# Reordering of the vector engine's gate/up evacuation steps around the Strassen product loop of the FFN

A Trainium2 kernel in raw Bass, reviewed for correctness before it was run.

## The reference

~~~python
import jax
import jax.numpy as jnp
from jax import lax
import numpy as np
D_MODEL = 1024
BATCH = 1
SEQ = 512
DEPTH = 2
DEC_BATCH = 8
DEC_SEQ = 4
PAST_LEN = 2048
PAGE_SIZE = 128
N_AB_LAYERS = (DEPTH + 1) // 2
N_C_LAYERS = DEPTH // 2
A_HEADS = 8
A_HEAD_DIM = 64
A_WIDTH = A_HEADS * A_HEAD_DIM
Q_BLOCK = 128
B_WIDTH = D_MODEL // 2
B_CONV = 3
AB_IN_WIDTH = 3 * A_WIDTH + A_HEADS + 3 * B_WIDTH
AB_OUT_WIDTH = A_WIDTH + B_WIDTH
C_HEADS = 8
C_KEY_DIM = 128
C_VAL_DIM = 128
C_QK_WIDTH = C_HEADS * C_KEY_DIM
C_V_WIDTH = C_HEADS * C_VAL_DIM
C_CONV = 4
C_CONV_WIDTH = 2 * C_QK_WIDTH + C_V_WIDTH
C_IN_WIDTH = C_CONV_WIDTH + C_V_WIDTH + 2 * C_HEADS
C_CHUNK = 64
D_FF = 2816
NORM_EPS = 1e-6
DT_MIN = 1e-3
DT_MAX = 1e-1
kernel_name = 'fox_shortconv_gdn_macaron_decode_step'
def rmsnorm(x, g):
    xf = x.astype(jnp.float32)
    y = xf * lax.rsqrt(jnp.mean(xf * xf, axis=-1, keepdims=True) + NORM_EPS)
    return (y * g.astype(jnp.float32)).astype(x.dtype)
def l2norm(x):
    xf = x.astype(jnp.float32)
    return xf * lax.rsqrt(jnp.sum(xf * xf, axis=-1, keepdims=True) + NORM_EPS)
def swiglu(x, w_gate, w_up, w_down):
    return (jax.nn.silu(x @ w_gate) * (x @ w_up)) @ w_down
def causal_depthwise_conv(u, buf, w):
    width = w.shape[0]
    length = u.shape[1]
    ext = jnp.concatenate([buf.astype(u.dtype), u], axis=1)
    out = ext[:, 0:length] * w[0]
    for j in range(1, width):
        out = out + ext[:, j:j + length] * w[j]
    return out, ext[:, length:]
def gather_pages(pool, layer, page_table):
    g = pool[layer, page_table]
    return g.reshape((g.shape[0], g.shape[1] * g.shape[2]) + g.shape[3:])
def fox_attention(q, k, v, logf, q_offset):
    bsz, lq, h, d = q.shape
    lk = k.shape[1]
    c_k = jnp.cumsum(logf.astype(jnp.float32), axis=1).transpose(0, 2, 1)
    qb = min(Q_BLOCK, lq)
    nb = lq // qb
    scale = d ** -0.5
    q_blocks = q.reshape(bsz, nb, qb, h, d).transpose(1, 0, 2, 3, 4)
    pos_blocks = (q_offset + jnp.arange(lq)).reshape(nb, qb)
    key_pos = jnp.arange(lk)
    def block(args):
        q_blk, q_pos = args
        s = jnp.einsum('bqhd,bkhd->bhqk', q_blk, k).astype(jnp.float32) * scale
        c_q = jnp.take(c_k, q_pos, axis=2)
        s = s + c_q[..., :, None] - c_k[..., None, :]
        s = jnp.where(key_pos[None, :] <= q_pos[:, None], s, -jnp.inf)
        p = jax.nn.softmax(s, axis=-1).astype(v.dtype)
        return jnp.einsum('bhqk,bkhd->bqhd', p, v)
    o = lax.map(block, (q_blocks, pos_blocks))
    return o.transpose(1, 0, 2, 3, 4).reshape(bsz, lq, h, d)
def gated_delta_rule(q, k, v, g, beta, s0):
    bsz, length, h, dk = q.shape
    dv = v.shape[-1]
    cs = min(C_CHUNK, length)
    pad = (-length) % cs
    if pad:
        pw = ((0, 0), (0, pad), (0, 0), (0, 0))
        q = jnp.pad(q, pw)
        k = jnp.pad(k, pw)
        v = jnp.pad(v, pw)
        g = jnp.pad(g, pw[:3])
        beta = jnp.pad(beta, pw[:3])
    n = (length + pad) // cs
    def chunks(t):
        t = t.reshape((bsz, n, cs) + t.shape[2:])
        return jnp.moveaxis(t, 3, 2).swapaxes(0, 1)
    qc, kc, vc, gc, bc = chunks(q), chunks(k), chunks(v), chunks(g), chunks(beta)
    G = jnp.cumsum(gc, axis=-1)
    incl = jnp.tril(jnp.ones((cs, cs), dtype=bool))
    strict = jnp.tril(jnp.ones((cs, cs), dtype=bool), -1)
    diff = G[..., :, None] - G[..., None, :]
    decay = jnp.where(incl, jnp.exp(jnp.where(incl, diff, 0.0)), 0.0)
    kk = jnp.einsum('nbhtd,nbhsd->nbhts', kc, kc)
    a_mat = jnp.where(strict, bc[..., :, None] * kk * decay, 0.0) + jnp.eye(cs, dtype=jnp.float32)
    w_v = lax.linalg.triangular_solve(a_mat, bc[..., None] * vc, left_side=True, lower=True, unit_diagonal=True)
    w_k = lax.linalg.triangular_solve(a_mat, (bc * jnp.exp(G))[..., None] * kc, left_side=True, lower=True, unit_diagonal=True)
    p = jnp.einsum('nbhtd,nbhsd->nbhts', qc, kc) * decay
    q_dec = jnp.exp(G)[..., None] * qc
    k_dec = jnp.exp(G[..., -1:] - G)[..., None] * kc
    g_last = jnp.exp(G[..., -1])
    def step(s, xs):
        w_v_c, w_k_c, p_c, q_dec_c, k_dec_c, gl = xs
        u = w_v_c - jnp.einsum('bhtk,bhvk->bhtv', w_k_c, s)
        o = jnp.einsum('bhtk,bhvk->bhtv', q_dec_c, s) + jnp.einsum('bhts,bhsv->bhtv', p_c, u)
        s = gl[..., None, None] * s + jnp.einsum('bhtv,bhtk->bhvk', u, k_dec_c)
        return s, o
    s_final, o = lax.scan(step, s0, (w_v, w_k, p, q_dec, k_dec, g_last))
    o = jnp.moveaxis(o.swapaxes(0, 1), 2, 3).reshape(bsz, n * cs, h, dv)[:, :length]
    return o, s_final
def mixer_ab(h, w_in, b_f, conv_w, w_out, past_kvf, conv_buf):
    bsz, length, _ = h.shape
    proj = h @ w_in
    splits = [A_WIDTH, 2 * A_WIDTH, 3 * A_WIDTH, 3 * A_WIDTH + A_HEADS,
              3 * A_WIDTH + A_HEADS + B_WIDTH, 3 * A_WIDTH + A_HEADS + 2 * B_WIDTH]
    q, k, v, f_pre, gate_b, gate_c, u = jnp.split(proj, splits, axis=-1)
    q = q.reshape(bsz, length, A_HEADS, A_HEAD_DIM)
    k = k.reshape(bsz, length, A_HEADS, A_HEAD_DIM)
    v = v.reshape(bsz, length, A_HEADS, A_HEAD_DIM)
    logf = jax.nn.log_sigmoid(f_pre.astype(jnp.float32) + b_f.astype(jnp.float32))
    if past_kvf is None:
        k_all, v_all, logf_all, q_offset = k, v, logf, 0
    else:
        k_past, v_past, logf_past = past_kvf
        k_all = jnp.concatenate([k_past, k], axis=1)
        v_all = jnp.concatenate([v_past, v], axis=1)
        logf_all = jnp.concatenate([logf_past.astype(jnp.float32), logf], axis=1)
        q_offset = k_past.shape[1]
    o_a = fox_attention(q, k_all, v_all, logf_all, q_offset).reshape(bsz, length, A_WIDTH)
    y_conv, new_buf = causal_depthwise_conv(gate_c * u, conv_buf, conv_w)
    o_b = gate_b * y_conv
    out = jnp.concatenate([o_a, o_b.astype(o_a.dtype)], axis=-1) @ w_out
    return out, (k, v, logf, new_buf)
def mixer_c(h, w_in, conv_w, a_log, dt_bias, norm_w, w_out, conv_buf, s0):
    bsz, length, _ = h.shape
    proj = h @ w_in
    qkv, z, b_pre, a_pre = jnp.split(proj, [C_CONV_WIDTH, C_CONV_WIDTH + C_V_WIDTH, C_CONV_WIDTH + C_V_WIDTH + C_HEADS], axis=-1)
    qkv_c, new_buf = causal_depthwise_conv(qkv, conv_buf, conv_w)
    qkv_c = jax.nn.silu(qkv_c)
    q, k, v = jnp.split(qkv_c, [C_QK_WIDTH, 2 * C_QK_WIDTH], axis=-1)
    q = l2norm(q.reshape(bsz, length, C_HEADS, C_KEY_DIM)) * (C_KEY_DIM ** -0.5)
    k = l2norm(k.reshape(bsz, length, C_HEADS, C_KEY_DIM))
    v = v.reshape(bsz, length, C_HEADS, C_VAL_DIM).astype(jnp.float32)
    beta = jax.nn.sigmoid(b_pre.astype(jnp.float32))
    g = -jnp.exp(a_log.astype(jnp.float32)) * jax.nn.softplus(a_pre.astype(jnp.float32) + dt_bias.astype(jnp.float32))
    o, s_new = gated_delta_rule(q, k, v, g, beta, s0.astype(jnp.float32))
    o = rmsnorm(o, norm_w) * jax.nn.silu(z.reshape(bsz, length, C_HEADS, C_VAL_DIM).astype(jnp.float32))
    out = o.reshape(bsz, length, C_V_WIDTH).astype(h.dtype) @ w_out
    return out, (new_buf, s_new)
def run_trunk(x, past, norm_g, ffn_w_gate, ffn_w_up, ffn_w_down,
              ab_w_in, ab_b_f, ab_conv_w, ab_w_out,
              c_w_in, c_conv_w, c_a_log, c_dt_bias, c_norm_w, c_w_out):
    bsz = x.shape[0]
    ab_states, c_states = [], []
    for layer in range(DEPTH):
        gains = norm_g[layer]
        hdn = rmsnorm(x, gains[0])
        x = x + 0.5 * rmsnorm(swiglu(hdn, ffn_w_gate[layer, 0], ffn_w_up[layer, 0], ffn_w_down[layer, 0]), gains[1])
        hdn = rmsnorm(x, gains[2])
        i = layer // 2
        if layer % 2 == 0:
            if past is None:
                kvf = None
                buf = jnp.zeros((bsz, B_CONV - 1, B_WIDTH), x.dtype)
            else:
                cache_a_k, cache_a_v, cache_a_logf, page_table, state_b_conv, _, _ = past
                kvf = (gather_pages(cache_a_k, i, page_table),
                       gather_pages(cache_a_v, i, page_table),
                       gather_pages(cache_a_logf, i, page_table))
                buf = state_b_conv[i]
            mix, st = mixer_ab(hdn, ab_w_in[i], ab_b_f[i], ab_conv_w[i], ab_w_out[i], kvf, buf)
            ab_states.append(st)
        else:
            if past is None:
                buf = jnp.zeros((bsz, C_CONV - 1, C_CONV_WIDTH), x.dtype)
                s0 = jnp.zeros((bsz, C_HEADS, C_VAL_DIM, C_KEY_DIM), jnp.float32)
            else:
                _, _, _, _, _, state_c_conv, state_c_S = past
                buf = state_c_conv[i]
                s0 = state_c_S[i]
            mix, st = mixer_c(hdn, c_w_in[i], c_conv_w[i], c_a_log[i], c_dt_bias[i], c_norm_w[i], c_w_out[i], buf, s0)
            c_states.append(st)
        x = x + rmsnorm(mix, gains[3])
        hdn = rmsnorm(x, gains[4])
        x = x + 0.5 * rmsnorm(swiglu(hdn, ffn_w_gate[layer, 1], ffn_w_up[layer, 1], ffn_w_down[layer, 1]), gains[5])
    ab_new = [jnp.stack(t) for t in zip(*ab_states)]
    c_new = [jnp.stack(t) for t in zip(*c_states)]
    return x, ab_new, c_new
def setup_inputs(seed: int = 0) -> dict:
    key = jax.random.key(seed)
    ks = jax.random.split(key, 24)
    f32 = jnp.float32
    n_pages = PAST_LEN // PAGE_SIZE
    n_used = DEC_BATCH * n_pages
    n_phys = n_used + max(1, n_used // 4)
    def nrm(k, shape, scale):
        return jax.random.normal(k, shape, f32) * scale
    logf_shape = (N_AB_LAYERS, n_phys, PAGE_SIZE, A_HEADS)
    dt = jnp.exp(jax.random.uniform(ks[21], (N_C_LAYERS, C_HEADS), f32, float(np.log(DT_MIN)), float(np.log(DT_MAX))))
    return {
        'x_prompt': nrm(ks[0], (BATCH, SEQ, D_MODEL), 1.0),
        'x_sample': nrm(ks[1], (DEC_BATCH, DEC_SEQ, D_MODEL), 1.0),
        'cache_a_k': nrm(ks[2], (N_AB_LAYERS, n_phys, PAGE_SIZE, A_HEADS, A_HEAD_DIM), 1.0),
        'cache_a_v': nrm(ks[3], (N_AB_LAYERS, n_phys, PAGE_SIZE, A_HEADS, A_HEAD_DIM), 1.0),
        'cache_a_logf': jax.nn.log_sigmoid(jax.random.uniform(ks[4], logf_shape, f32, 1.0, 5.0) + nrm(ks[5], logf_shape, 0.5)),
        'page_table': jax.random.permutation(ks[6], n_phys)[:n_used].reshape(DEC_BATCH, n_pages).astype(jnp.int32),
        'state_b_conv': nrm(ks[7], (N_AB_LAYERS, DEC_BATCH, B_CONV - 1, B_WIDTH), 1.0),
        'state_c_conv': nrm(ks[8], (N_C_LAYERS, DEC_BATCH, C_CONV - 1, C_CONV_WIDTH), 1.0),
        'state_c_S': nrm(ks[9], (N_C_LAYERS, DEC_BATCH, C_HEADS, C_VAL_DIM, C_KEY_DIM), 0.1),
        'norm_g': 1.0 + nrm(ks[10], (DEPTH, 6, D_MODEL), 0.05),
        'ffn_w_gate': nrm(ks[11], (DEPTH, 2, D_MODEL, D_FF), D_MODEL ** -0.5),
        'ffn_w_up': nrm(ks[12], (DEPTH, 2, D_MODEL, D_FF), D_MODEL ** -0.5),
        'ffn_w_down': nrm(ks[13], (DEPTH, 2, D_FF, D_MODEL), D_FF ** -0.5),
        'ab_w_in': nrm(ks[14], (N_AB_LAYERS, D_MODEL, AB_IN_WIDTH), D_MODEL ** -0.5),
        'ab_b_f': jax.random.uniform(ks[15], (N_AB_LAYERS, A_HEADS), f32, 1.0, 5.0),
        'ab_conv_w': nrm(ks[16], (N_AB_LAYERS, B_CONV, B_WIDTH), B_CONV ** -0.5),
        'ab_w_out': nrm(ks[17], (N_AB_LAYERS, AB_OUT_WIDTH, D_MODEL), AB_OUT_WIDTH ** -0.5),
        'c_w_in': nrm(ks[18], (N_C_LAYERS, D_MODEL, C_IN_WIDTH), D_MODEL ** -0.5),
        'c_conv_w': nrm(ks[19], (N_C_LAYERS, C_CONV, C_CONV_WIDTH), C_CONV ** -0.5),
        'c_a_log': jnp.log(jax.random.uniform(ks[20], (N_C_LAYERS, C_HEADS), f32, 1.0, 16.0)),
        'c_dt_bias': dt + jnp.log(-jnp.expm1(-dt)),
        'c_norm_w': 1.0 + nrm(ks[22], (N_C_LAYERS, C_VAL_DIM), 0.05),
        'c_w_out': nrm(ks[23], (N_C_LAYERS, C_V_WIDTH, D_MODEL), C_V_WIDTH ** -0.5),
    }
def reference(x_prompt, x_sample, cache_a_k, cache_a_v, cache_a_logf, page_table,
              state_b_conv, state_c_conv, state_c_S,
              norm_g, ffn_w_gate, ffn_w_up, ffn_w_down,
              ab_w_in, ab_b_f, ab_conv_w, ab_w_out,
              c_w_in, c_conv_w, c_a_log, c_dt_bias, c_norm_w, c_w_out):
    y_prompt, ab_p, c_p = run_trunk(x_prompt, None, norm_g, ffn_w_gate, ffn_w_up, ffn_w_down,
                                    ab_w_in, ab_b_f, ab_conv_w, ab_w_out,
                                    c_w_in, c_conv_w, c_a_log, c_dt_bias, c_norm_w, c_w_out)
    past = (cache_a_k, cache_a_v, cache_a_logf, page_table, state_b_conv, state_c_conv, state_c_S)
    y_sample, ab_s, c_s = run_trunk(x_sample, past, norm_g, ffn_w_gate, ffn_w_up, ffn_w_down,
                                    ab_w_in, ab_b_f, ab_conv_w, ab_w_out,
                                    c_w_in, c_conv_w, c_a_log, c_dt_bias, c_norm_w, c_w_out)
    a_k_prompt, a_v_prompt, a_logf_prompt, b_conv_prompt = ab_p
    a_k_sample, a_v_sample, a_logf_sample, b_conv_sample = ab_s
    c_conv_prompt, c_S_prompt = c_p
    c_conv_sample, c_S_sample = c_s
    return (y_prompt, y_sample,
            a_k_prompt, a_v_prompt, a_logf_prompt,
            a_k_sample, a_v_sample, a_logf_sample,
            b_conv_prompt, b_conv_sample,
            c_conv_prompt, c_conv_sample,
            c_S_prompt, c_S_sample)
_drawn_inputs = setup_inputs
def setup_inputs(seed=0):
    import zlib
    import numpy as np
    out = dict(_drawn_inputs(seed))
    spreads = {}
    factors = {}
    for name, (base, spread) in spreads.items():
        noise = np.random.default_rng([zlib.crc32(name.encode()), seed]).standard_normal(out[name].shape)
        drawn = base * np.exp(spread * noise) if base else spread * noise
        out[name] = jnp.asarray(drawn.astype(out[name].dtype))
    for name, factor in factors.items():
        out[name] = (out[name] * factor).astype(out[name].dtype)
    return out
~~~

## The kernel before

This version failed with a data race:

~~~text
RaceCondition: Single-core race (core 0)
READ(rstd_rows_61) without proper synchronization with prior op WRITE(rstd_rows_61) which is DVE instruction #94, but this READ is only synchronized with DVE instructions through #91.
Prior Instruction I-28562 : DVE TensorTensor wait:S[ffn_vector]>=34 out=[dt.float32@rstd_rows_61_set+272:[[544, 128], [1, 272]]] in=[dt.float32@rstd_rows_61_set:[[544, 128], [1, 272]], dt.float32@ps_set+1536:[[4096, 128], [1, 272]]] op=AluOpType.add  update:S[ffn_vector]++1
Current Instruction I-28566 : DVE TensorTensor wait:S[unit_done]>=4 out=[dt.float32@scratch_57_set+1632:[[2176, 128], [1, 544]]] in=[dt.float32@ps_set+3072:[[4096, 128], [512, 2], [1, 272]], dt.float32@rstd_rows_61_set:[[544, 128], [1, 544]]] op=AluOpType.mult  update:S[ffn_vector]++1
~~~

Parts that the change does not touch are left out, as marked.

~~~python
from contextlib import ExitStack
import numpy as np
import concourse.bass as bass
from concourse import mybir
from concourse.alu_op_type import AluOpType as ALU
F32 = mybir.dt.float32
F32R = mybir.dt.float32r
I32 = mybir.dt.int32
ACT = mybir.ActivationFunctionType
AX = mybir.AxisListType
P = 128
D_MODEL = 1024
KD = D_MODEL // P
SEQ = 512
DEC_B = 8
DEC_S = 4
NS = DEC_B * DEC_S
T = SEQ + NS
TH = T // 2
PT = SEQ // P
D_FF = 2816
KF = D_FF // P
DEPTH = 2
EPS = 1e-6
def half_of(h):
    return slice(h * TH, (h + 1) * TH)
KU = KF // 2
RAW = 4
MAGIC = 0x5F3759DF
A_HEADS = 8
A_DIM = 64
A_WIDTH = A_HEADS * A_DIM
NP = A_HEADS // 2
PAGE = 128
PAGES = 2048 // PAGE
B_WIDTH = D_MODEL // 2
B_CONV = 3
MB = B_WIDTH // P
NEG = -1e30
TINY = 1e-15
KR = 8
GP = 4
C_HEADS = 8
C_CONV = 4
KH = KD // 2
PROD = 7
RING = 5
HP = KF // 2 - 1
WP = 2 * HP
LATE = 10
PRODUCTS = (("a11", 0), ("s2", 1), ("s1", 3), ("s3", 2), ("a12", 0), ("s4", 3), ("a22", 2))
GH = 4
LEVELS = 7
STAGES = {
# ... lines 55 to 102 left out
PRIMED = 2
PRIMED_SEMS = ("o_decode_ready", "y_accumulated", "conv_ready", "conv_acc")
SUBLAYERS = [("ffn", 0, 0), ("ab", 0, 0), ("ffn", 0, 1), ("ffn", 1, 0), ("c", 1, 0), ("ffn", 1, 1)]
def build(nc, io, subs=SUBLAYERS):
    stack = ExitStack()
    with stack:
        sems = {}
        def sem(name):
            if name not in sems:
                sems[name] = stack.enter_context(nc.semaphore(name))
# ... lines 113 to 245 left out
        QUAD = GH * P * 4
# ... lines 247 to 249 left out
        TILES = ("p_t", "u_mat", "kd0", "x_m", "t1", "v", "x_t0", "b", "e", "u", "osq", "o", "state", "kd1", "x_t1",
                 "e_masked", "e_scaled", "mt0", "mt1", "gm")
        homes = [dict(zip(TILES, hd_slots[0:15] + scr_slots + hd_slots[16:17])), dict(zip(TILES, w_slots))]
        PARITY = {"kd": 2, "x_t": 2, "mt": 2}
        BY_FEATURE = ("v", "kd", "b", "u_vec", "o", "osq")
# ... lines 255 to 262 left out
        SAMPLE = (("gm", "e_scaled", "x_m"), ("e", "mt", "o"), ("e_masked", "u_vec"), ("u",), ("x_t",), ("p_t",), ("t1",),
# ... lines 264 to 313 left out
        QUARTER = KH * TH * 4
# ... lines 315 to 322 left out
        RING_AT = {1: ((24576, 32768), (34816, 36864), (26624, 38912), (28672, 40960), (30720, 43008)),
# ... lines 324 to 332 left out
        ps = stack.enter_context(nc.psum_tensor("ps", [P, 8, 512], F32))
# ... lines 334 to 353 left out
        def ffn_sources(l, w):
            gate, up = rows(io["ffn_w_gate"][l, w]), rows(io["ffn_w_up"][l, w])
            down = rows(io["ffn_w_down"][l, w])
            gate_up = lambda i, j: (gate, up)[j % 2][:, :, bass.ds(i * (2 * P) + (j // 2) * P, P)]
            down_of = lambda i, j: down[:, (j % 2) * KU:(j % 2 + 1) * KU, bass.ds(i * (2 * P) + (j // 2) * P, P)]
            return gate_up, down_of
# ... lines 360 to 414 left out
                start = 1
            with e.Fori(start, g["quads"]) as i:
                for j in range(4):
                    sp_unit(e, g, i, j)
        def act_split(e, n, i, nk):
            if not nk:
                return
            e.wait_ge(sem(f"w_raw{n % RAW}"), i * 16 + 16 * (n // RAW + 1))
            if n >= 2:
                e.wait_ge(sem("unit_done"), i * 4 + (n - 1))
            e.copy(w_hi[:, n % 2, 0:nk * P], raw[:, n % RAW, 0:nk * P]).then_inc(sem("w_hi_ready"), 1)
        def dve_split(e, n, i, nk):
            if not nk:
                return
            e.wait_ge(sem("w_hi_ready"), i * 4 + (n + 1))
            e.tensor_tensor(w_lo[:, n % 2, 0:nk * P], raw[:, n % RAW, 0:nk * P],
                            w_hi[:, n % 2, 0:nk * P].bitcast(F32), ALU.subtract).then_inc(sem("w_lo_ready"), 1)
        def parts_of(x_hi, x_lo, kx):
            return (x_lo, x_hi) if x_hi is h_hi and kx >= LATE else (x_hi, x_lo)
        def pe_passes(e, n, k, x_hi, x_lo, kx, bank, h, first, last):
            wh, wl = (w[:, n % 2, k * P:(k + 1) * P] for w in (w_hi, w_lo))
            x_hi, x_lo = parts_of(x_hi, x_lo, kx)
            for w, x in ((wh, x_hi), (wh, x_lo), (wl, x_hi)):
                mm = e.matmul(ps[:, bank + h, 0:TH], w, x[:, kx, half(h)], start=first and w is wh and x is x_hi,
                              stop=last and w is wl)
            return mm
        def pe_unit(e, n, i, nk, x_hi, x_lo, k0, bank, first, last, after=None, ahead=None):
            e.wait_ge(sem("w_lo_ready"), i * 4 + (n + 1))
            for k in range(nk):
                if ahead:
                    ahead(k)
                wh, wl = (w[:, n % 2, k * P:(k + 1) * P] for w in (w_hi, w_lo))
                xh, xl = parts_of(x_hi, x_lo, k0 + k)
                for w, x in ((wh, xh), (wh, xl), (wl, xh)):
                    for h in range(2):
                        mm = e.matmul(ps[:, bank + h, 0:TH], w, x[:, k0 + k, half(h)],
                                      start=first and k == 0 and w is wh and x is xh,
                                      stop=last and k == nk - 1 and w is wl)
                if k == nk - 1:
                    mm.then_inc(sem("unit_done"), 1)
                if after:
                    after(k)
        def pe_head(e, s, units, between=None):
            base = 2 * KD * s
            def squares(h, k):
                e.wait_ge(sem("x_squared"), base - 2 * KD + h * KD + k + 1)
                e.matmul(ps[:, 4 + h, 0:TH], ones[:, :], square_strip(h, k), start=k == 0, stop=k == KD - 1,
                         skip_group_check=True).then_inc(sem("squares_summed"), 1)
            if s == 0:
                e.wait_ge(sem("x_ready"), KD)
            for h in range(2):
                if s:
                    e.wait_ge(sem("tail_out"), 2 * s - 1 + h)
                for at, (n, bank) in enumerate(units):
                    e.wait_ge(sem("w_lo_ready"), n + 1)
                    for k in range(KD):
                        if at == 0:
                            e.wait_ge(sem("hd_lo_ready"), base + h * KD + k + 1)
                        mm = pe_passes(e, n, k, hd_hi, hd_lo, k, bank, h, k == 0, k == KD - 1)
                        if at == 0 and h == 0 and k == 0 and s:
                            pe_last_sums(e, s - 1)
                        if at == 0 and s:
                            squares(h, k)
                        if at == 0 and h == 0 and k == 4 and s:
                            pe_rows(e, s - 1, 1)
                    if h == 1:
                        mm.then_inc(sem("unit_done"), 1)
                    if h == 1 and at == 0 and between:
                        between(e)
        def pe_sums(e, s, h, parts, first, last):
            for x, part in enumerate(parts):
                for i, at in enumerate((0, P, TH - P)):
                    mm = e.matmul(ps[:, 4 + h, i:i + 1], scr[:, part, h * TH + at:h * TH + at + P], ones[:, 0:1],
                                  start=first and x == 0 and i == 0, stop=last and x == len(parts) - 1,
                                  skip_group_check=True)
            if last:
                mm.then_inc(sem("y_summed"), 1)
        def pe_last_sums(e, s):
            g = out_gemm(s)
            e.wait_ge(sem("y_squared"), y_base[g["name"]] + KD + len(tails_of(g)))
            pe_sums(e, s, 1, tuple(m % 2 for m in tails_of(g)), False, True)
        def pe_first_rows(e):
            e.wait_ge(sem("vector_stage"), nth["row_diag_ready"])
            for h in range(2):
                mm = e.matmul(ps[:, 6 + h, 0:TH], ones[:, :], row_diag[:, half(h)], start=True, stop=True)
            mm.then_inc(sem("tensor_stage"), reached("row_rstd_spread"))
        def pe_rows(e, s, h):
            e.wait_ge(sem("diag_ready"), 2 * s + h + 1)
            e.matmul(ps[:, 6 + h, 0:TH], ones[:, :], strip(6 + h), start=True, stop=True).then_inc(sem("rstd_spread"), 1)
        def quads(e, g, body, peel):
            n = g["quads"] - (1 if peel else 0)
            with e.Fori(0, n) as i:
                body(i, False)
            if peel:
                body(g["quads"] - 1, True)
        def vector_steps():
            steps = [("gate", 0), *(("xn", x) for x in range(2 * KD)), ("up", 0), ("hidden", 0), ("low", 0)]
            steps += [*(("x_part", n) for n in range(3)), ("gate", 1), *(("part", q) for q in range(3))]
            steps += [("x_part", 3), ("part", 3), ("x_part", 4), ("part", 4)]
            for q in range(PROD * WP):
                p, idx = q // PROD, q % PROD
                steps += [(x, p) for x in {1: ("u_sum",), 2: ("w_sum",), 3: ("quarter",), 6: ("sums",)}.get(idx, ())]
                steps += [("gated", p // 2)] * (idx == 0 and p % 2 == 0 and p > 0)
                steps += [("pair_low", p // 2)] * (idx == 2 and p % 2 == 0 and 0 < p // 2 < LATE // 2)
                steps += [("part", q + RING)] * (q + RING < PROD * WP)
                steps += [("x_part", 5 + q)] * (q < 2) + [("up", 1), ("hidden", 1)] * (q == 2) + [("low", 1)] * (q == 4)
                steps += [("late", x) for x in late_at(q) if q < PROD * WP - 1]
            return steps + [("gated", HP)] + [("late", x) for x in range(7, KF - LATE)]
        def scalar_steps():
            steps = [("silu", 0), ("high", 0), *(("x_part", n) for n in range(3)), ("part", 0), ("part", 1), ("silu", 1)]
            steps += [("part", 2), ("x_part", 3), ("part", 3), ("x_part", 4), ("part", 4)]
            for q in range(PROD * WP):
                p, idx = q // PROD, q % PROD
                steps += [("p1", p)] * (idx == 0) + [("gates", p // 2 + 1)] * (idx == 0 and p % 2)
                steps += [("pair_high", p // 2)] * (idx == 1 and p % 2 == 0 and 0 < p // 2 < LATE // 2)
                steps += [("corner", p)] * (idx == 4)
                steps += [("part", q + RING)] * (q + RING < PROD * WP)
                steps += [("x_part", 5 + q)] * (q < 2) + [("high", 1)] * (q == 4)
                steps += [("late", x) for x in late_at(q)]
            return steps + [("late", x) for x in range(9, KF - LATE)]
        def late_at(q):
            return {1: (0, 1), 2: (2, 3), 3: (4,), 4: (5, 6), 5: (7, 8)}.get(q - PROD * WP + RING + 1, ())
        FFN_STEPS = {"vector": vector_steps(), "scalar": scalar_steps(),
                     "gpsimd": [("x_sum", n) for n in range(4)] + [("w_sum", 4 * p + n) for p in range(WP) for n in range(4)]}
        ffn_nth = {x: {what: n + 1 for n, what in enumerate(steps)} for x, steps in FFN_STEPS.items()}
        ffn_passed = {x: 0 for x in FFN_STEPS}
        def did(engine, *what):
            n = len(FFN_STEPS[engine])
            assert FFN_STEPS[engine][ffn_passed[engine] % n] == what, (what, FFN_STEPS[engine][ffn_passed[engine] % n])
            ffn_passed[engine] += 1
            return 1
        def ffn_step(engine, f, *what):
            return f * len(FFN_STEPS[engine]) + ffn_nth[engine][what]
        def wait_step(e, engine, f, *what):
            e.wait_ge(sem(f"ffn_{engine}"), ffn_step(engine, f, *what))
        def ffn_of(g):
            return ffns.index((int(g["name"][-2]), int(g["name"][-1])))
        def last_slot(g):
            return (g["first"] + 3) % 2
        def part_rows(ap):
            return ap.rearrange("p (k n) -> p k n", n=P)
        def weight_part(x, idx):
            return (w_pair[x][:, 0:KH, 0:P], part_rows(w_sums[x][:, 1, :]), w_pair[x][:, 0:KH, P:2 * P],
                    part_rows(w_sums[x][:, 0, :]), w_pair[x][:, KH:KD, 0:P], w_pair[x][:, KH:KD, P:2 * P],
                    part_rows(w_sums[x][:, 1, :]))[idx]
        def pair_tiles(t, i):
            return t[:, 2 * i:2 * i + 2, :].rearrange("p a t -> p (a t)")
        def sp_gate_up(e, g, down):
            f = ffn_of(g)
            l, w = int(g["name"][-2]), int(g["name"][-1])
            for j in range(4):
                sp_unit(e, g, 0, j)
            of = (rows(io["ffn_w_gate"][l, w]), rows(io["ffn_w_up"][l, w]))
            for p in range(WP):
                if p < 2:
                    e.wait_ge(sem("w_lo_ready"), g["first"] + 4)
                else:
                    wait_step(e, "vector", f, "part", PROD * (p - 1) - 1)
                at = (1 + p // 2) * 2 * P
                for x in range(2):
                    k = slice(x * KH, (x + 1) * KH)
                    e.dma_start(w_pair[p % 2][:, k, :], of[p % 2][:, k, at:at + 2 * P]).then_inc(sem(f"w_pair{p % 2}"), 16)
            for j in range(4):
                wait_step(e, "vector", f, "part", PROD * (WP - (1 if (down["first"] + j) % RAW < 2 else 0)) - 1)
                sp_unit(e, down, 0, j)
        def pair_landed(e, f, p):
            e.wait_ge(sem(f"w_pair{p % 2}"), 32 * ((WP * f + p) // 2 + 1))
        def pool_gate_up(e, g):
            f = ffn_of(g)
            for n, (to, a, b, op) in enumerate(((2, 3, 6, ALU.add), (1, 2, 0, ALU.subtract), (3, 0, 3, ALU.subtract),
                                                (5, 4, 1, ALU.subtract))):
                wait_step(e, "vector", f, "xn", (7, 11, 11, 15)[n])
                if n:
                    wait_step(e, "gpsimd", f, "x_sum", n - 1)
                e.tensor_tensor(x_sums[:, to, :, :], x_sums[:, a, :, :], x_sums[:, b, :, :],
                                op).then_inc(sem("ffn_gpsimd"), did("gpsimd", "x_sum", n))
            for p in range(WP):
                x = p % 2
                if p == 1:
                    e.wait_ge(sem("unit_done"), g["first"] + 4)
                pair_landed(e, f, p)
                b11, b12, b21, b22 = (w_pair[x][:, k:k + KH, m:m + P] for k in (0, KH) for m in (0, P))
                t3, t2 = (part_rows(w_sums[x][:, y, :]) for y in range(2))
                e.tensor_tensor(t3, b22, b12, ALU.subtract).then_inc(sem("ffn_gpsimd"), did("gpsimd", "w_sum", 4 * p))
                wait_step(e, "gpsimd", f, "w_sum", 4 * p)
                e.tensor_tensor(t2, t3, b11, ALU.add).then_inc(sem("ffn_gpsimd"), did("gpsimd", "w_sum", 4 * p + 1))
                e.tensor_tensor(b12, b12, b11, ALU.subtract).then_inc(sem("ffn_gpsimd"), did("gpsimd", "w_sum", 4 * p + 2))
                wait_step(e, "gpsimd", f, "w_sum", 4 * p + 1)
                wait_step(e, "vector", f, "part", PROD * p + 1)
                e.tensor_tensor(t2, b21, t2, ALU.subtract).then_inc(sem("ffn_gpsimd"), did("gpsimd", "w_sum", 4 * p + 3))
        def pe_product(e, g, q):
            f, p, idx = ffn_of(g), q // PROD, q % PROD
            name, at = PRODUCTS[idx]
            bank = 4 * (p % 2) + at
            slot, par = q % RING, last_slot(g)
            if idx == 0 and p < 2:
                wait_step(e, "vector", f, "hidden", p)
            if idx == 0 and p >= 2:
                wait_step(e, "vector", f, "sums", p - 2)
                wait_step(e, "scalar", f, "corner", p - 2)
            if p == 0:
                wait_step(e, "vector", f, "x_part", (0, 2, 2, 3, 4, 5, 6)[idx])
            if name == "a12":
                wait_step(e, "scalar", f, "p1", p)
            if name == "s4":
                wait_step(e, "vector", f, "w_sum", p)
            if name == "a22":
                wait_step(e, "vector", f, "quarter", p)
            wait_step(e, "vector", f, "part", q)
            wh, wl = ring_hi[par][slot], ring_lo[par][slot]
            for k in range(KH):
# ... lines 626 to 666 left out
        X_ORDER = (0, 2, 1, 3, 4, 5, 6)
        def act_x_part(e, g, n):
# ... lines 669 to 673 left out
            if n >= 3:
                e.wait_ge(sem("unit_done"), g["first"] + 4)
            e.copy(xp_hi[x][:, :, :], x_sums[:, x, :, :]).then_inc(sem("ffn_scalar"), did("scalar", "x_part", n))
        def dve_x_part(e, g, n):
            f, x = ffn_of(g), X_ORDER[n]
            wait_step(e, "scalar", f, "x_part", n)
            e.tensor_tensor(xp_lo[x][:, :, :], x_sums[:, x, :, :], xp_hi[x][:, :, :].bitcast(F32),
                            ALU.subtract).then_inc(sem("ffn_vector"), did("vector", "x_part", n))
        def act_late(e, f, x):
            wait_step(e, "vector", f, "gated", (LATE + x) // 2)
            e.copy(h_lo[:, LATE + x, :], h_raw[:, LATE + x, :]).then_inc(sem("ffn_scalar"), did("scalar", "late", x))
        def dve_late(e, f, x):
            wait_step(e, "scalar", f, "late", x)
            e.tensor_tensor(h_hi[:, LATE + x, :], h_raw[:, LATE + x, :], h_lo[:, LATE + x, :].bitcast(F32),
                            ALU.subtract).then_inc(sem("ffn_vector"), did("vector", "late", x))
        def act_gate_up(e, g, s):
            f, first = ffn_of(g), g["first"]
            if s == 0:
                e.preload_act_table(ACT.Silu)
            def silu(j):
                wait_step(e, "vector", f, "gate", j)
                e.activation(scr[:, j, :], scr[:, j, :], ACT.Silu).then_inc(sem("ffn_scalar"), did("scalar", "silu", j))
            def high(j):
                wait_step(e, "vector", f, "hidden", j)
                e.copy(h_hi[:, j, :], scr[:, 2 + j, :]).then_inc(sem("ffn_scalar"), did("scalar", "high", j))
            act_split(e, first + 2, 0, KD)
            if s:
                act_root(e, s)
                e.preload_act_table(ACT.Silu)
            act_split(e, first + 3, 0, KD)
            silu(0)
            high(0)
            for n in range(3):
                act_x_part(e, g, n)
            for q in range(2):
                act_part(e, g, q)
            silu(1)
            act_part(e, g, 2)
            for n in (3, 4):
                act_x_part(e, g, n)
                act_part(e, g, n)
            for q in range(PROD * WP):
                p, idx = q // PROD, q % PROD
                bank, pairs = 4 * (p % 2), p // 2
                product_done(e, f, q)
                if idx == 0:
                    if p:
                        wait_step(e, "vector", f, "u_sum", p - 1)
                    e.copy(p1_out[:, :], ps[:, bank, 0:TH]).then_inc(sem("ffn_scalar"), did("scalar", "p1", p))
                    if p % 2:
                        wait_step(e, "vector", f, "sums", p - 1)
                        e.activation(gate_buf[:, TH:4 * TH], gate_buf[:, TH:4 * TH],
                                     ACT.Silu).then_inc(sem("ffn_scalar"), did("scalar", "gates", pairs + 1))
                if idx == 1 and p % 2 == 0 and 0 < pairs < LATE // 2:
                    wait_step(e, "vector", f, "gated", pairs)
                    e.copy(pair_tiles(h_hi, pairs), up_buf).then_inc(sem("ffn_scalar"), did("scalar", "pair_high", pairs))
                if idx == 4 and p % 2 == 0:
                    if pairs:
                        wait_step(e, "vector", f, "gated", pairs)
                    e.activation(gate_buf[:, 0:TH], ps[:, bank, 0:TH],
                                 ACT.Silu).then_inc(sem("ffn_scalar"), did("scalar", "corner", p))
                if idx == 4 and p % 2:
                    if pairs == 0:
                        wait_step(e, "vector", f, "low", 1)
                    elif pairs < LATE // 2:
                        wait_step(e, "vector", f, "pair_low", pairs)
                    else:
                        wait_step(e, "vector", f, "gated", pairs)
                    e.copy(up_buf[:, 0:TH], ps[:, bank, 0:TH]).then_inc(sem("ffn_scalar"), did("scalar", "corner", p))
                if q + RING < PROD * WP:
                    act_part(e, g, q + RING)
                if q < 2:
                    act_x_part(e, g, 5 + q)
                if q == 4:
                    high(1)
                if q == PROD * WP - (3 if last_slot(g) else 2):
                    wait_step(e, "vector", f, "part", PROD * WP - 1)
                    act_split(e, first + 4, 0, KU)
                for x in late_at(q):
                    act_late(e, f, x)
            act_split(e, first + 5, 0, KU)
            for x in range(9, KF - LATE):
                act_late(e, f, x)
        def dve_gated(e, f, i):
            p = 2 * (i - 1)
            wait_step(e, "vector", f, "sums", p + 1)
            wait_step(e, "scalar", f, "gates", i)
            wait_step(e, "scalar", f, "corner", p + 1)
            to = up_buf if i < LATE // 2 else pair_tiles(h_raw, i)
            e.tensor_tensor(to, gate_buf, up_buf, ALU.mult).then_inc(sem("ffn_vector"), did("vector", "gated", i))
        def dve_sums(e, f, p, idx):
            bank = 4 * (p % 2)
            to = up_buf if p % 2 else gate_buf
            if idx == 1:
                wait_step(e, "scalar", f, "p1", p)
                e.tensor_tensor(u_sum, p1_out[:, :], ps[:, bank + 1, 0:TH],
                                ALU.add).then_inc(sem("ffn_vector"), did("vector", "u_sum", p))
            if idx == 2:
                wait_step(e, "vector", f, "u_sum", p)
                e.tensor_tensor(w_sum, u_sum, ps[:, bank + 3, 0:TH],
                                ALU.add).then_inc(sem("ffn_vector"), did("vector", "w_sum", p))
            if idx == 3:
                wait_step(e, "vector", f, "w_sum", p)
                e.tensor_tensor(to[:, 3 * TH:4 * TH], w_sum, ps[:, bank + 2, 0:TH],
                                ALU.add).then_inc(sem("ffn_vector"), did("vector", "quarter", p))
            if idx == 6:
                e.tensor_tensor(to[:, TH:3 * TH].rearrange("p (x t) -> p x t", x=2),
                                u_sum.unsqueeze(1).to_broadcast([P, 2, TH]), ps[:, bank + 2:bank + 4, 0:TH],
                                ALU.add).then_inc(sem("ffn_vector"), did("vector", "sums", p))
        def dve_gate_up(e, g, s):
            f, first = ffn_of(g), g["first"]
            l, n_pre = pre_of(s)
            def gate(j):
                e.wait_ge(sem("unit_done"), first + 2 * j + 1)
                e.tensor_tensor(halves(scr[:, j, :]), cols(4 * j), halves(rb[:, :]),
                                ALU.mult).then_inc(sem("ffn_vector"), did("vector", "gate", j))
            def hidden(j):
                e.wait_ge(sem("unit_done"), first + 2 * j + 2)
                e.tensor_tensor(halves(scr[:, 2 + j, :]), cols(4 * j + 2), halves(rb[:, :]),
                                ALU.mult).then_inc(sem("ffn_vector"), did("vector", "up", j))
                wait_step(e, "scalar", f, "silu", j)
                wait_step(e, "vector", f, "up", j)
                e.tensor_tensor(scr[:, 2 + j, :], scr[:, j, :], scr[:, 2 + j, :],
                                ALU.mult).then_inc(sem("ffn_vector"), did("vector", "hidden", j))
            def low(j):
                wait_step(e, "scalar", f, "high", j)
                e.tensor_tensor(h_lo[:, j, :], scr[:, 2 + j, :], h_hi[:, j, :].bitcast(F32),
                                ALU.subtract).then_inc(sem("ffn_vector"), did("vector", "low", j))
            dve_rstd_x(e, s, first + 2)
            dve_split(e, first + 3, 0, KD)
            gate(0)
            for h, parts in ((1, (3, 6)), (0, (0, 4))):
                for k in range(KD):
                    e.scalar_tensor_tensor(x_sums[:, parts[k // KH], k % KH, :], xT[:, k, half(h)], gain(l, n_pre, k),
                                           rb[:, half(h)], ALU.mult, ALU.mult
                                           ).then_inc(sem("ffn_vector"), did("vector", "xn", (1 - h) * KD + k))
            hidden(0)
            low(0)
            for n in range(3):
                dve_x_part(e, g, n)
            gate(1)
            for q in range(3):
                dve_part(e, g, q)
            for n in (3, 4):
                dve_x_part(e, g, n)
                dve_part(e, g, n)
            for q in range(PROD * WP):
                p, idx = q // PROD, q % PROD
                pairs = p // 2
                product_done(e, f, q)
                dve_sums(e, f, p, idx)
                if idx == 0 and p % 2 == 0 and p:
                    dve_gated(e, f, pairs)
                if idx == 2 and p % 2 == 0 and 0 < pairs < LATE // 2:
                    wait_step(e, "scalar", f, "pair_high", pairs)
                    e.tensor_tensor(pair_tiles(h_lo, pairs), up_buf, pair_tiles(h_hi, pairs).bitcast(F32),
                                    ALU.subtract).then_inc(sem("ffn_vector"), did("vector", "pair_low", pairs))
                if q + RING < PROD * WP:
                    dve_part(e, g, q + RING)
                if q < 2:
                    dve_x_part(e, g, 5 + q)
                if q == 2:
                    hidden(1)
                if q == 4:
                    low(1)
                if q == PROD * WP - (3 if last_slot(g) else 2):
                    dve_split(e, first + 4, 0, KU)
                for x in late_at(q) if q < PROD * WP - 1 else ():
                    dve_late(e, f, x)
            dve_gated(e, f, HP)
            for x in (7, 8):
                dve_late(e, f, x)
            dve_split(e, first + 5, 0, KU)
            for x in range(9, KF - LATE):
                dve_late(e, f, x)
        def bank_of(j):
            return 2 * j
        def proj_count(g):
            return 4 * sum(gemms[x]["quads"] for x in order[:order.index(g["name"])] if gemms[x]["kind"] == "proj")
        def pe_proj(e, g, s=None, after_head=None, ahead=None):
            p0 = proj_count(g)
            if g["lead"] is not None:
                pe_head(e, s, ((g["n0"], 0), (g["n0"] + 1, 6)), after_head)
            def body(i, start):
                for j in range(start, 4):
                    if start and j == 1 and g["name"] == "c_qkv":
                        e.wait_ge(sem("vector_stage"), nth["hist_out"])
                    if start and j == 2:
                        e.wait_ge(sem("mean_ready"), s + 1)
                    if start and j == 3:
                        e.wait_ge(sem("lead_ready"), 1 if g["name"] == "ab_qkv" else lead_c)
                    if p0 or not (isinstance(i, int) and i == 0):
                        e.wait_ge(sem("proj_ready"), i * 4 + (p0 + j - 3))
                    if ahead and isinstance(i, int) and i == 1:
                        ahead(j)
                    pe_unit(e, g["first"] + j, i, KD, hd_hi, hd_lo, 0, 2 * j, True, True)
            body(0, 1 if g["lead"] is not None else 0)
            if ahead:
                assert g["quads"] == 2
                body(1, 0)
                return
            with e.Fori(1, g["quads"]) as i:
                body(i, 0)
        lead_c = 1 + ("ab_qkv" in gemms)
        def act_proj(e, g, out=None, ahead=True, before=None):
            if g["lead"] is not None:
                act_split(e, g["n0"] + 2, 0, KD)
            def body(i, last):
                for j in range(4):
                    n = g["first"] + j
                    if before and last:
                        before(j)
                    if ahead or not last or j < 2:
                        act_split(e, n + 2, i, nk_of(n + 2 + 4 * (g["quads"] - 1)) if last else KD)
                    if out:
                        out(e, i, j)
            quads(e, g, body, True)
        def dve_proj(e, g, out, s=None, lead=None, waits=True, ahead=True):
            if g["lead"] is not None:
                dve_rstd_x(e, s, g["n0"] + 2)
                e.wait_ge(sem("unit_done"), g["n0"] + 2)
                lead(e)
            def body(i, last):
                for j in range(4):
                    n = g["first"] + j
                    if ahead or not last or j < 2:
                        dve_split(e, n + 2, i, nk_of(n + 2 + 4 * (g["quads"] - 1)) if last else KD)
                    if waits:
                        e.wait_ge(sem("unit_done"), i * 4 + (n + 1))
                    out(e, i, j)
            quads(e, g, body, True)
        def y_count(g):
            return KD * [x for x in order if gemms[x]["kind"] in ("down", "out")].index(g["name"])
        def per_quad(g):
            return 2 if g["kind"] == "down" else 4
        def tails_of(g):
            return (KD - 1,) if g["kind"] == "down" else (KD - 2, KD - 1)
        def pe_y(e, g, s, state_changes=None):
            per, n_end = per_quad(g), g["first"] + 4 * (g["quads"] - 1)
            x_hi, x_lo = (h_hi, h_lo) if g["kind"] == "down" else (hd_hi, hd_lo)
            def whole(i, j):
                n = g["first"] + j
                t = j // 2 if per == 2 else j
                opens = per == 4 or j % 2 == 0
                if g["name"] == "ab_out" and isinstance(i, int) and i == 0 and j == 0:
                    for k in range(MB):
                        for h in range(2):
                            mm = pe_passes(e, n, k, x_hi, x_lo, k, 0, h, False, k == MB - 1)
                    mm.then_inc(sem("unit_done"), 1)
                    return
                late = None
                if g["kind"] == "down" and isinstance(i, int) and i == 0 and j < 2:
                    f = ffn_of(g)
                    if j == 0:
                        wait_step(e, "vector", f, "pair_low", LATE // 2 - 1)
                        wait_step(e, "vector", f, "sums", WP - 2)
                        wait_step(e, "scalar", f, "corner", WP - 2)
                    def late(k):
                        if j * KU + k >= LATE:
                            wait_step(e, "vector", f, "late", j * KU + k - LATE)
                if opens and not (isinstance(i, int) and i == 0 and t < 2):
                    e.wait_ge(sem("y_squared"), i * per + (y_base[g["name"]] + t - 1))
                if g["name"] == "c_out" and isinstance(i, int) and i == 0:
                    if j == 0:
                        e.wait_ge(sem("mixed_parts"), KD + 1)
                        for k in range(KD):
                            mm = pe_passes(e, n, k, x_hi, x_lo, k, 0, 1, k == 0, k == KD - 1)
# ... lines 941 to 1219 left out
        ROWS_AT = ((2, 0), (2, 1), (3, 2), (3, 3), (5, 4), (5, 5), (6, 6), (6, 7), (8, 8), (8, 9))
        STEPS = 2 * NP * PT
        FIRST_PAIR_AT = 84
# ... lines 1223 to 1230 left out
        GROUPS = PAGES // GP
# ... lines 1232 to 1235 left out
        EP, ES = 2 + SEQ, DEC_S + 2
        W = EP + DEC_B * ES - 2
# ... lines 1238 to 2589 left out
        CP, CS = C_CONV - 1 + SEQ, C_CONV - 1 + DEC_S
        CW = CP + DEC_B * CS
# ... lines 2592 to 3220 left out
_INS = ["x_prompt", "x_sample", "cache_a_k", "cache_a_v", "cache_a_logf", "page_table", "state_b_conv",
        "state_c_conv", "state_c_S", "norm_g", "ffn_w_gate", "ffn_w_up", "ffn_w_down", "ab_w_in", "ab_b_f",
        "ab_conv_w", "ab_w_out", "c_w_in", "c_conv_w", "c_a_log", "c_dt_bias", "c_norm_w", "c_w_out"]
_OUTS = {
# ... lines 3225 to 3239 left out
def kernel(**inputs):
# ... lines 3241 to 3244 left out
    for name in _INS:
        a = np.ascontiguousarray(inputs[name])
        arrays[f"in_{name}_dram"] = a
        io[name] = nc.dram_tensor(f"in_{name}_dram", a.shape, mybir.dt.from_np(a.dtype), kind="ExternalInput").ap()
    for i, (name, shape) in enumerate(_OUTS.items()):
        io[name] = nc.dram_tensor(f"out_{i}_dram", shape, F32, kind="ExternalOutput").ap()
# ... lines 3251 to 3254 left out
~~~

## The change

The FFN's vector stream borrows the row buffer `rb` (`rstd_rows`) for the running sums `u_sum` and `w_sum` once the row factors are no longer needed. The change splits the evacuation of the up projection from the gate-times-up product: `up(j)` scales the PSUM result by `rb`, and `hidden(j)` multiplies it by the activated gate. `up(1)` now runs at the end of trip `q == 0`, ahead of the first `u_sum`, while `hidden(1)` stays at `q == 2`. The step table `vector_steps` is changed to match, so every semaphore target derived from it follows.

~~~diff
--- before.py
+++ after.py
@@ -516,9 +516,9 @@
                 steps += [(x, p) for x in {1: ("u_sum",), 2: ("w_sum",), 3: ("quarter",), 6: ("sums",)}.get(idx, ())]
                 steps += [("gated", p // 2)] * (idx == 0 and p % 2 == 0 and p > 0)
                 steps += [("pair_low", p // 2)] * (idx == 2 and p % 2 == 0 and 0 < p // 2 < LATE // 2)
                 steps += [("part", q + RING)] * (q + RING < PROD * WP)
-                steps += [("x_part", 5 + q)] * (q < 2) + [("up", 1), ("hidden", 1)] * (q == 2) + [("low", 1)] * (q == 4)
+                steps += [("x_part", 5 + q)] * (q < 2) + [("up", 1)] * (q == 0) + [("hidden", 1)] * (q == 2) + [("low", 1)] * (q == 4)
                 steps += [("late", x) for x in late_at(q) if q < PROD * WP - 1]
             return steps + [("gated", HP)] + [("late", x) for x in range(7, KF - LATE)]
         def scalar_steps():
             steps = [("silu", 0), ("high", 0), *(("x_part", n) for n in range(3)), ("part", 0), ("part", 1), ("silu", 1)]
@@ -786,12 +786,13 @@
             def gate(j):
                 e.wait_ge(sem("unit_done"), first + 2 * j + 1)
                 e.tensor_tensor(halves(scr[:, j, :]), cols(4 * j), halves(rb[:, :]),
                                 ALU.mult).then_inc(sem("ffn_vector"), did("vector", "gate", j))
-            def hidden(j):
+            def up(j):
                 e.wait_ge(sem("unit_done"), first + 2 * j + 2)
                 e.tensor_tensor(halves(scr[:, 2 + j, :]), cols(4 * j + 2), halves(rb[:, :]),
                                 ALU.mult).then_inc(sem("ffn_vector"), did("vector", "up", j))
+            def hidden(j):
                 wait_step(e, "scalar", f, "silu", j)
                 wait_step(e, "vector", f, "up", j)
                 e.tensor_tensor(scr[:, 2 + j, :], scr[:, j, :], scr[:, 2 + j, :],
                                 ALU.mult).then_inc(sem("ffn_vector"), did("vector", "hidden", j))
@@ -806,8 +807,9 @@
                 for k in range(KD):
                     e.scalar_tensor_tensor(x_sums[:, parts[k // KH], k % KH, :], xT[:, k, half(h)], gain(l, n_pre, k),
                                            rb[:, half(h)], ALU.mult, ALU.mult
                                            ).then_inc(sem("ffn_vector"), did("vector", "xn", (1 - h) * KD + k))
+            up(0)
             hidden(0)
             low(0)
             for n in range(3):
                 dve_x_part(e, g, n)
@@ -831,8 +833,10 @@
                 if q + RING < PROD * WP:
                     dve_part(e, g, q + RING)
                 if q < 2:
                     dve_x_part(e, g, 5 + q)
+                if q == 0:
+                    up(1)
                 if q == 2:
                     hidden(1)
                 if q == 4:
                     low(1)
~~~

## The check

The check is the build for the chip, then a run in the instruction-level simulator with its race detector on. The run must end, and the outputs must be finite and agree with the reference within bounds. The ways it can end:

A. it passes
B. a data race: two accesses to the same memory (SBUF, PSUM or DRAM) that nothing orders, a PSUM bank conflict among them
C. a semaphore race: a wait that different increments can meet, or an increment or clear that is not ordered with a wait and can change what the wait sees
D. deadlock or hang: instructions wait on each other for ever, whether the build finds the cycle, the simulator stops, or the run times out
E. NaN or inf turns up in an output or on the way
F. wrong values: finite, but they differ from the reference by more than the check allows
G. a read of memory that was never written or still holds another tile's data, or an access out of bounds
H. the build refuses the kernel: no space, an operand or instruction that the hardware rules do not allow, or a check of the builder such as low-precision accumulation
I. the chip stops the program with an error

## The review, before the run

**`rb` against `u_sum` and `w_sum` (highest risk).** The reported write goes to `rstd_rows+272` and reads `rstd_rows+0` and `ps+1536`. That is `w_sum` = `u_sum` + bank 3, so `u_sum` is `rb[:, 0:272]` and `w_sum` is `rb[:, 272:544]`. In the old order `up(1)` read `rb` at `q == 2`, after both had overwritten it. That would have given wrong values as well as a race.

The visible readers of `rb` are `gate(0)`, the 16 `xn` steps, `up(0)`, `gate(1)` and `up(1)`. After the change all five come before `u_sum` of p = 0, which runs at `q == 1`. No later read of the row factors appears in `dve_gate_up`. The next sublayer calls `dve_rstd_x` again.

**Step numbers.**
- `gate 0` is 1, `xn` is 2–17, `up 0`/`hidden 0`/`low 0` are 18–20, and `x_part 0..2` are 21–23.
- `gate 1` is 24, and the following parts and x_parts reach 31.
- In trip 0, `part 5` is 32, `x_part 5` is 33 and `up 1` is 34.
- In trip 1, `u_sum` is 35, `part 6` is 36 and `x_part 6` is 37.
- In trip 2, `w_sum` is 38, `part 7` is 39 and `hidden 1` is 40.

The old table put `u_sum` at 34, which matches the `ffn_vector>=34` in the tool message. The emitted order in `dve_gate_up` (`dve_part`, `dve_x_part`, `up(1)`) matches the table, so the assert in `did` holds. The total per FFN is unchanged, and every `wait_step` is computed from the table.

**Least trusted place: `up(1)` then `u_sum`.** Step 34 reads `rb[:, 0:544]` and step 35 writes `rb[:, 0:272]` on the same engine, with no `ffn_vector` wait between them. `u_sum` waits only for `product_done` and `("p1", 0)`, and neither depends on step 34. This is write-after-read on an in-order engine. The Trainium skill's "VectorE: DVE Perf Modes" page warns about same-engine read-after-write, which is what the detector caught; it does not name this direction.

The same pattern seems to exist already. `hidden(1)` reads `scr[:, 1, :]` at step 40. `quarter` 0 then writes `gate_buf[:, 3 * TH:4 * TH]` while waiting only for `product_done` and `w_sum` (38). The waits suggest that `gate_buf` lies over `scr[:, 0:2]`, though the allocation is hidden. `w_sum` waits for `u_sum` (35), which covers step 34 and closes the second half of `rb`.

**Read-after-write around `hidden(1)`.** It waits for `("silu", 1)` and `("up", 1)`, so both inputs are ordered. `low(1)` waits for `("high", 1)`, which waits for `hidden` 1.

**PSUM banks 6 and 7.** `up(1)` reads `cols(6)` after `unit_done >= first + 4`. During p = 0 the PE writes banks 0–3 only, since `bank = 4 * (p % 2) + at`. The first product into banks 4–7 waits for `("hidden", 1)`, now step 40 and after `up 1`. ScalarE's `p1` copy reads bank 0. The bank × quadrant rule on the Trainium skill's "PSUM — Partial Sum Buffer" page is therefore kept.

**`scr[:, 3, :]` written two trips earlier.** Its old contents belong to the head, and the PE matmuls of the head precede unit `first + 3`. `up_buf` is not written until p = 1: ScalarE's corner waits for `("low", 1)`, and the vector writes follow `low(1)` in order. No visible op uses row 3 between trips 0 and 2.

**Deadlock.** `up(1)` needs `unit_done >= first + 4`. `act_x_part` for n = 3 already waits for that, and `dve_x_part(3)` follows it before the loop. The wait at `q == 0` is already satisfied and adds no cycle. `up(0)` followed by `hidden(0)` emits the old sequence.

**Numerics and shapes.** The instructions are the same with the same operands. Only the position of `up(1)` moves, and it now sees unmodified row factors.

**Residual risk.** The earlier run stopped in the first FFN, so later phases of this layout are unproven. Many allocation lines are not shown.

Chances: A 0.66, B 0.19, C 0.02, D 0.03, E 0.02, F 0.04, G 0.02, H 0.01, I 0.01.

Forecast: A

## The result

The version failed with a data race.

~~~text
RaceCondition: Single-core race (core 0)
WRITE(rstd_rows_61) without proper synchronization with prior op READ(rstd_rows_61) which is DVE instruction #91, but this WRITE is only synchronized with DVE instructions through #83.
Prior Instruction I-28554 : DVE TensorTensor wait:S[unit_done]>=4 out=[dt.float32@scratch_57_set+1632:[[2176, 128], [1, 544]]] in=[dt.float32@ps_set+3072:[[4096, 128], [512, 2], [1, 272]], dt.float32@rstd_rows_61_set:[[544, 128], [1, 544]]] op=AluOpType.mult  update:S[ffn_vector]++1
Current Instruction I-28557 : DVE TensorTensor wait:S[ffn_scalar]>=14 out=[dt.float32@rstd_rows_61_set:[[544, 128], [1, 272]]] in=[dt.float32@p1_out_284_set:[[272, 128], [1, 272]], dt.float32@ps_set+512:[[4096, 128], [1, 272]]] op=AluOpType.add  update:S[ffn_vector]++1
~~~

## The repair

A later version passed the same check. Against the failing version:

~~~diff
--- before.py
+++ after.py
@@ -760,26 +760,31 @@
             wait_step(e, "scalar", f, "gates", i)
             wait_step(e, "scalar", f, "corner", p + 1)
             to = up_buf if i < LATE // 2 else pair_tiles(h_raw, i)
             e.tensor_tensor(to, gate_buf, up_buf, ALU.mult).then_inc(sem("ffn_vector"), did("vector", "gated", i))
         def dve_sums(e, f, p, idx):
             bank = 4 * (p % 2)
             to = up_buf if p % 2 else gate_buf
             if idx == 1:
                 wait_step(e, "scalar", f, "p1", p)
+                wait_step(e, "vector", f, *(("sums", p - 1) if p else ("up", 1)))
                 e.tensor_tensor(u_sum, p1_out[:, :], ps[:, bank + 1, 0:TH],
                                 ALU.add).then_inc(sem("ffn_vector"), did("vector", "u_sum", p))
             if idx == 2:
                 wait_step(e, "vector", f, "u_sum", p)
                 e.tensor_tensor(w_sum, u_sum, ps[:, bank + 3, 0:TH],
                                 ALU.add).then_inc(sem("ffn_vector"), did("vector", "w_sum", p))
             if idx == 3:
                 wait_step(e, "vector", f, "w_sum", p)
+                if p < 2:
+                    wait_step(e, "vector", f, *(("hidden", 1), ("low", 1))[p])
+                else:
+                    wait_step(e, "vector", f, "pair_low" if p % 2 and p // 2 < LATE // 2 else "gated", p // 2)
                 e.tensor_tensor(to[:, 3 * TH:4 * TH], w_sum, ps[:, bank + 2, 0:TH],
                                 ALU.add).then_inc(sem("ffn_vector"), did("vector", "quarter", p))
             if idx == 6:
                 e.tensor_tensor(to[:, TH:3 * TH].rearrange("p (x t) -> p x t", x=2),
                                 u_sum.unsqueeze(1).to_broadcast([P, 2, TH]), ps[:, bank + 2:bank + 4, 0:TH],
                                 ALU.add).then_inc(sem("ffn_vector"), did("vector", "sums", p))
         def dve_gate_up(e, g, s):
             f, first = ffn_of(g), g["first"]
             l, n_pre = pre_of(s)
~~~

## Which parts matter

Each of these was run through the same check:

- only the part of the repair at lines 769 to 769 (from `e.tensor_tensor(u_sum, p1_out[:, :], ps[:, bank + 1, 0:TH],`) of the failing version: failed with a data race ("RaceCondition: Single-core race (core 0) / WRITE(scratch_57) without proper synchronization with prior op READ(scratch_57) which is DVE instruction #97, but this WRITE is only synchronized with DVE instructions through #95. / Prior Instruction I-28570 : DVE TensorTensor wait:S[ffn_vector]>=34 out=[dt.float32@scratch_57_set+1632:[[2176, 128], [1, 544]]] in=[dt.float32@scratch_57_set+544:[[2176, 128], [1, 544]], dt.float32@scratch_57_set+1632:[[2176, 128], [1, 544]]] op=AluOpType.mult  update:S[ffn_vector]++1")
- only the part of the repair at lines 777 to 777 (from `e.tensor_tensor(to[:, 3 * TH:4 * TH], w_sum, ps[:, bank + 2, 0:TH],`) of the failing version: failed with a data race, as before

## Why

**The fault.** After the change, two neighbouring VectorE instructions use the same bytes of `rstd_rows` with no semaphore between them. `up(1)` reads all 544 columns through `halves(rb[:, :])`. The first `u_sum` then writes columns 0 to 271. In the failing version that write is preceded by `product_done(e, f, q)` and `wait_step(e, "scalar", f, "p1", p)` only.

**The numbers.** In the `vector` table for the first FFN, `up 1` is step 34 and the `u_sum` of p = 0 is step 35. The message numbers the read as DVE #91, so step n is #(n + 57). Two other reports give the same offset:
- In the earlier failure, `w_sum` was step 37 and is printed as #94.
- In the first part-run, `hidden 1` is step 40 and is printed as #97.

The writer's `wait:S[ffn_scalar]>=14` is also countable. In the `scalar` table, 13 steps come before the loop, so `p1` of p = 0 is step 14. The pair is therefore `up(1)` at the end of trip q = 0 and `u_sum` in trip q = 1.

"Only synchronized … through #83" means step 26, which is `("part", 1)`. `pe_product` for q = 1 waits for exactly that step through `wait_step(e, "vector", f, "part", q)`. Vector progress reaches `u_sum` by way of that product, assuming `product_done`, whose body is left out, waits for the product's end. Step 26 is eight short of step 34. The detector does not take VectorE's program order as ordering for this write-after-read.

**What the change did achieve.** Moving `up(1)` forward removed the earlier race, in which `up(1)` read row factors that `u_sum` and `w_sum` had already overwritten. It turned a read after the write into a write after the read, without ordering the new pair.

**The repair.** Two waits in `dve_sums` matter:
- `wait_step(e, "vector", f, *(("sums", p - 1) if p else ("up", 1)))` makes the first `u_sum` wait for step 34. Alone, it moves the failure to the next place. The report becomes a WRITE of `scratch_57` against the read by `hidden(1)`, #97, synchronized only through #95. That is step 38, `w_sum`, the one vector wait that `quarter` had. The writer is not printed. `quarter` of p = 0 fits, if `gate_buf` overlies `scr[:, 0:2]`.
- The wait before `quarter` orders that write after `("hidden", 1)` for p = 0. Alone, it leaves the original race.

Both are needed, and together they pass. Each waits for the completion of the earlier reader, so they establish the order rather than hide the report.

**Not settled.** The hunks were run whole. The branches for later p (`("sums", p - 1)`, `("low", 1)`, `"pair_low"`, `"gated"`) were not run separately. The need for the first of them is not established. `sums` reads `u_sum` at idx 6, and the next p's second product waits for a part that is issued in an earlier trip, so the product does not cover that read. For even p, however, `dve_gated` already waits for `("sums", p - 1)` ahead of `u_sum`. For odd p, ScalarE waits for it before `gates`, and whether that reaches `u_sum` depends on `dve_part`, whose body is left out.

## On a chip

Nothing shown establishes harm on a chip for this direction. The Trainium skill's "VectorE: DVE Perf Modes" page measures stale data for a same-engine read after a write with no semaphore, but gives no measurement of a later write overtaking an earlier read. What is shown is the detector's objection.

## The review in hindsight

The review named the exact pair and chose another letter, with 0.19 on B. It wrote that `u_sum` waits only for `product_done` and `("p1", 0)`, "and neither depends on step 34". It then set this aside with "This is write-after-read on an in-order engine."

The unchecked assumption was that the detector accepts program order on one engine for that direction. The earlier message already showed same-engine ordering being judged by semaphore count ("only synchronized with DVE instructions through #91"). That case was a read after a write, so it was a strong hint rather than proof.

The support offered was unsound: "The same pattern seems to exist already." The version before had stopped at its `up(1)`, step 39, ahead of `hidden(1)` and `quarter`. That run gave no evidence that the check accepts the pattern. It was very likely the next race: the first part-run names `hidden(1)` as the reader, and with the wait before `quarter` added the check passed.

Counting what product 1 carries, step 26 against the 34 needed, would have shown the gap in the detector's own terms.

## What to carry to other kernels

When a step is moved ahead of the instruction that reuses its input buffer, check that the reusing write waits for that read, even when both sit on one engine. Program order on VectorE did not satisfy the race detector here. For each reuse, compute the highest step that the writer's waits imply and compare it with the reader's step. An identical pattern elsewhere in the kernel counts as evidence only if a run got past it.
